# A change to a kernel

A Trainium2 kernel in raw Bass. Each change is traced through the code before it is run; then its result is given, and at the end why.

## The inputs

From the reference program:

~~~python
D_MODEL = 1024
BATCH = 1
SEQ = 256
DEPTH = 1
RET_HEADS = 4
RET_QK_DIM = 128
RET_V_DIM = 256
RET_CHUNK = 128
RET_QK_W = RET_HEADS * RET_QK_DIM
RET_V_W = RET_HEADS * RET_V_DIM
NA_HEADS = 8
NA_HEAD_DIM = 64
NA_W = NA_HEADS * NA_HEAD_DIM
GRID_W = 64
NA_WIN_ROWS = 8
NA_WIN_COLS = 16
NA_Q_BLOCK_COLS = 16
NA_K_BLOCK_COLS = 32
NA_REL_ROWS = 2 * NA_WIN_ROWS - 1
NA_REL_COLS = 2 * NA_WIN_COLS - 1
D_FF = 2816
RMS_EPS = 1e-6
ROPE_BASE = 10000.0
NEG_INF = -1e30
MIX_SPLITS = (RET_QK_W, RET_QK_W, RET_V_W, RET_V_W, NA_W, NA_W, NA_W, D_MODEL, D_MODEL)
MIX_IN_W = sum(MIX_SPLITS)
DEPTH_2 = 2
N_MIXERS = 2
N_A = (DEPTH_2 + 1) // 2
N_B = DEPTH_2 // 2
WIDTH = 3 * D_MODEL // 2
LRU_HEADS = 12
LRU_BLOCK = WIDTH // LRU_HEADS
CONV_A = 4
CONV_B = 3
LRU_C = 8.0
NORM_EPS = 1e-6
_drawn_inputs = setup_inputs
def setup_inputs(seed=0):
    out = dict(first_inputs(seed))
    for name, value in second_inputs(seed + 1).items():
        if name != "x":
            out[name + "_2"] = value
    return out
def setup_inputs(seed=0):
    import zlib
    import numpy as np
    out = dict(_drawn_inputs(seed))
    spreads = {}
    factors = {'na_rel_bias': 8.0,
     'ffn2_post_norm': 3.031,
     'norm_g_2': 3.491,
     'a_conv_b_2': 3.123,
     'a_gate_b_2': 8.0,
     'final_g_2': 2.836}
    for name, (base, spread) in spreads.items():
        noise = np.random.default_rng([zlib.crc32(name.encode()), seed]).standard_normal(out[name].shape)
        drawn = base * np.exp(spread * noise) if base else spread * noise
        out[name] = __import__('jax').numpy.asarray(drawn.astype(out[name].dtype))
    for name, factor in factors.items():
        out[name] = (out[name] * factor).astype(out[name].dtype)
    return out
~~~

## The kernel

This version passes the check below. Parts that the changes do not touch are left out, as marked.

~~~python
from contextlib import ExitStack
import numpy as np
import concourse.bass as bass
from concourse import mybir
F32 = mybir.dt.float32
F32R = mybir.dt.float32r
ALU = mybir.AluOpType
ACT = mybir.ActivationFunctionType
P = 128
S = 256
T = S // P
DM = 1024
KD = DM // P
FF = 2816
W2 = 1536
CH = W2 // P
RH, RQ, RV = 4, 128, 256
NH, ND = 8, 64
GW, GR = 64, S // 64
WIN = 16
REL_R, REL_C = 15, 31
EPS = 1e-6
BIG = 1e30
UNIT = 512
GROUP = 4 * UNIT
RING = 6
STAGES = [("f1_in", 22), ("f1_out", 11), ("mix_in", 26), ("na_out", 2), ("ret_out", 4), ("mix_out", 4),
          ("f2_in", 22), ("f2_out", 11), ("a_in", 12), ("a_out", 6), ("b_in", 24), ("b_out", 6)]
NG = sum(n for _, n in STAGES)
FIRST_GROUP = {name: sum(n for _, n in STAGES[:i]) for i, (name, _) in enumerate(STAGES)}
GROUPS = dict(STAGES)
ACC_READERS = {"f1_in": "V" * 11, "f1_out": "V", "mix_in": "AAAVVAAVVAAAA", "na_out": "V", "mix_out": "V",
               "f2_in": "V" * 11, "f2_out": "V", "a_in": "AA", "a_out": "V", "b_in": "V" * 12, "b_out": "V"}
ACC_ORDER = "".join(ACC_READERS.values())
FIRST_ACC = {}
for _name in ACC_READERS:
    FIRST_ACC[_name] = sum(len(v) for k, v in ACC_READERS.items() if k in FIRST_ACC)
FILL_COUNTS = [("t0", 4), ("f1_in", 11), ("t1", 4), ("nq", 2), ("nk", 2), ("rq", 2), ("rk", 2), ("rs", 4), ("rp", 4),
               ("yna", 2), ("yret", 4), ("merged", 4), ("t2", 4), ("f2_in", 11), ("t3", 4),
               ("a_in", 4), ("t4", 4), ("b_in", 12)]
FIRST_FILL = {name: sum(n for _, n in FILL_COUNTS[:i]) for i, (name, _) in enumerate(FILL_COUNTS)}
SPLIT_COUNTS = [("t0", 4), ("f1_in", 11), ("t1", 4), ("yna", 2), ("yret", 4), ("merged", 4), ("t2", 4),
                ("f2_in", 11), ("t3", 4), ("gate", 6), ("t4", 4), ("b_in", 12)]
FIRST_SPLIT = {name: sum(n for _, n in SPLIT_COUNTS[:i]) for i, (name, _) in enumerate(SPLIT_COUNTS)}
A_STRAIGHT, A_PAIRS = 4, 8
RELEASE = []
# ... lines 47 to 57 left out
NORMS = [(0, False, 0.0, None), (1, True, 0.5, "f1_out"), (2, True, 1.0, "mix_out"), (3, True, 0.5, "f2_out"),
         (4, False, 1.0, "a_out"), (5, False, 1.0, "b_out")]
NEXT_GROUP = [FIRST_GROUP[name] for name in ("f1_in", "mix_in", "f2_in", "a_in", "b_in")] + [NG]
class Chain:
    def __init__(self, engine, semaphore):
        self.engine, self.semaphore, self.base, self.n = engine, semaphore, 0, 0
    def __call__(self, instruction):
        instruction.then_inc(self.semaphore, 1)
        self.n += 1
        self.engine.wait_ge(self.semaphore, self.base + self.n)
def build(nc, weights, x_in, gains, ident_in, rot_in, colmask_in, dist_in, decay_in, lam_in, bias_in, gate_w_in,
          gate_b_in, conv_a_in, conv_ab_in, conv_b_in, out):
    with ExitStack() as ctx:
        base = nc.sbuf_base + (-nc.sbuf_base) % 32
        cursor = [base]
        def at(name, shape, dt, offset):
            return nc.alloc_sbuf_tensor_at(name, shape, dt, offset=offset)
        def sb(name, shape, dt=F32):
            size = 4 * int(np.prod(shape[1:]))
            size += -size % 32
            tensor = at(name, shape, dt, cursor[0])
            cursor[0] += size
            return tensor
        def sem(name):
            return ctx.enter_context(nc.semaphore(name))
        w_lo = at("w_lo", [P, RING, GROUP], F32R, cursor[0])
        raw = sb("raw", [P, RING, GROUP])
        w_hi = sb("w_hi", [P, RING, GROUP], F32R)
        xT_hi = sb("xT_hi", [P, KD, S], F32R)
        xT_lo = sb("xT_lo", [P, KD, S], F32R)
# ... lines 88 to 114 left out
        area = cursor[0] + (base - cursor[0]) % 1024
        temp_at = nc.sbuf_usable_end - 4 * T * DM - 64
        temp_at = temp_at() if callable(temp_at) else temp_at
        temp_at -= temp_at % 32
        assert temp_at - area >= 67584, temp_at - area
        tmp = at("tmp", [P, T, DM], F32, temp_at)
        hT_hi = at("hT_hi", [P, FF // P, S], F32R, area)
        hT_lo = at("hT_lo", [P, FF // P, S], F32R, area + 22528)
# ... lines 123 to 128 left out
        yretT_lo = at("yretT_lo", [P, KD, S], F32R, area + 8192)
        rqT = at("rqT", [P, RH, S], F32, area + 16384)
        rkT = at("rkT", [P, RH, S], F32, area + 20480)
        m_ret = at("m_ret", [P, T, DM], F32, area + 16384)
        rv = at("rv", [P, T, RH * RV], F32, area + 24576)
        ynaT_hi = at("ynaT_hi", [P, NH // 2, S], F32R, area + 24576)
        ynaT_lo = at("ynaT_lo", [P, NH // 2, S], F32R, area + 28672)
        decay = at("decay", [P, RH, T, S], F32, area + 32768)
        m_na = at("m_na", [P, T, DM], F32, area + 32768)
        y_ret = at("y_ret", [P, T, RH * RV], F32, area + 40960)
        y_na = at("y_na", [P, T, NH * ND], F32, area + 49152)
        stage = at("stage", [P, T, 512], F32, area + 53248)
        rot_b = at("rot_b", [P, T, 512], F32, area + 57344)
        dist = at("dist", [P, 2, T, S], F32, temp_at + 4096)
        bias_raw = at("bias_raw", [P, 2, GR, GW], F32, area + 61440)
        bias_m = at("bias_m", [P, 2, GR, GW], F32, area + 63488)
        neg_s = at("neg_s", [P, 2, S], F32, area + 65536)
        prob = at("prob", [P, 2, S], F32, temp_at)
        probT = at("probT", [P, 2, T, P], F32, temp_at + 2048)
        u = at("u", [P, CH, S], F32, area)
        ri = at("ri", [P, CH, 2, S], F32, area + 12288)
        av = at("av", [P, CH, S], F32, area + 36864)
        gate_w = at("gate_w", [P, CH, 2, P], F32, area + 51200)
        a_stage = [at("a_stage0", [P, T, 512], F32, area + 63488), at("a_stage1", [P, T, 512], F32, temp_at)]
        yg = at("yg", [P, 4, 512], F32, temp_at)
        yT_hi = at("yT_hi", [P, CH, S], F32R, area + 51200)
        yT_lo = at("yT_lo", [P, CH, S], F32R, area + 12288)
        b_gate = at("b_gate", [P, T, 256], F32, area)
        b_prod = at("b_prod", [P, 2, T, 256], F32, area + 2048)
        b_conv = at("b_conv", [P, S], F32, area + 6144)
        b_y = at("b_y", [P, 2, S], F32, area + 7168)
        acc = ctx.enter_context(nc.psum_tensor("acc", [P, T, 2, UNIT], F32))
        aux = ctx.enter_context(nc.psum_tensor("aux", [P, 4, UNIT], F32))
        landed = [sem(f"landed{i}") for i in range(RING)]
        half_landed, half_hi, half_lo = sem("half_landed"), sem("half_hi"), sem("half_lo")
        hi_done = sem("hi_done")
        lo_done = sem("lo_done")
        group_used = sem("group_used")
        acc_full = [sem(f"acc_full{t}") for t in range(T)]
        acc_free_act = [sem(f"acc_free_act{t}") for t in range(T)]
        acc_free_dve = [sem(f"acc_free_dve{t}") for t in range(T)]
        gate_ready = [sem(f"gate_ready{t}") for t in range(T)]
        bank_full = sem("bank_full")
        bank_hi = sem("bank_hi")
        bank_free = sem("bank_free")
        consts_in = sem("consts_in")
        x_landed = [sem(f"x_landed{t}") for t in range(T)]
        ident_landed = sem("ident_landed")
        gain0_landed = sem("gain0_landed")
# ... lines 178 to 215 left out
        pair_taken = sem("pair_taken")
        gate_tanh_ready = sem("gate_tanh_ready")
        q_ready = sem("q_ready")
        y_low = sem("y_low")
        mult_ready = sem("mult_ready")
        yg_ready = sem("yg_ready")
        b_y_ready = sem("b_y_ready")
        stored = sem("stored")
        def wait_acc_free(pe, t, n):
            a = ACC_ORDER[:n].count("A")
            v = n - a
            if a:
                pe.wait_ge(acc_free_act[t], a)
            if v:
                pe.wait_ge(acc_free_dve[t], v)
        def act_frees(t, instruction):
            instruction.then_inc(acc_free_act[t], 1)
        def pair_bank(b):
            return acc[:, b % 4 // 2, b % 2]
        block = ctx.enter_context(nc.Block())
        @block.sync
        def _(sp):
            sp.dma_start(x[:, 0, :], x_in[0:P, :]).then_inc(x_landed[0], 16)
            sp.dma_start(gain_pre[:], gains[0:1, :].partition_broadcast(P)).then_inc(gain0_landed, 16)
            for g in range(RING):
                if g == 0:
                    sp.dma_start(raw[:, 0, 0:GROUP // 2], weights[0][:, 0:GROUP // 2]).then_inc(half_landed, 16)
                    sp.dma_start(raw[:, 0, GROUP // 2:], weights[0][:, GROUP // 2:]).then_inc(landed[0], 16)
                else:
                    sp.dma_start(raw[:, g, :], weights[g]).then_inc(landed[g], 16)
                if g == 1:
                    sp.dma_start(x[:, 1, :], x_in[P:2 * P, :]).then_inc(x_landed[1], 16)
            for g in range(RING, NG):
                kind, n = RELEASE[g - RING]
                sp.wait_ge({"used": group_used, "acc": acc_full[1], "ret": ret_acc_full, "pair": pair_full}[kind], n)
                sp.dma_start(raw[:, g % RING, :], weights[g]).then_inc(landed[g % RING], 16)
            for t in range(T):
                for h in range(2):
# ... lines 254 to 258 left out
        def _(pool):
# ... lines 260 to 264 left out
            def load_gains(n, post, pre):
                if post is not None:
                    pool.dma_start(gain_post[:], gains[post:post + 1, :].partition_broadcast(P)).then_inc(gains_in, 16)
                pool.dma_start(gain_pre[:], gains[pre:pre + 1, :].partition_broadcast(P)).then_inc(gains_in, 16)
# ... lines 269 to 275 left out
            def load_bias(s):
                t, h = s // NH, s % NH
                if s >= 2:
                    pool.wait_ge(bias_ready, s - 1)
                for r in range(2):
                    first = GR - 1 - 2 * t - r
                    pool.dma_start(bias_raw[r * GW:(r + 1) * GW, s % 2], bias_in[:, h, first:first + GR, :])\
                        .then_inc(bias_in_s[s % 2], 16)
# ... lines 284 to 293 left out
            def mask_bias(s):
                pool.wait_ge(bias_in_s[s % 2], 32 * (s // 2 + 1))
                if s == 0:
                    pool.wait_ge(consts_in, 16 * 8)
                if s >= 2:
                    pool.wait_ge(s_reduced, s - 1)
                g.tensor_tensor(bias_m[:, s % 2], bias_raw[:, s % 2],
                                colmask[:].unsqueeze(1).to_broadcast([P, GR, GW]), ALU.add).then_inc(bias_ready, 1)
                if s + 2 < T * NH:
                    load_bias(s + 2)
            mask_bias(0)
            mask_bias(1)
            for n in range(2 * T):
                t = n % T
                pool.wait_ge(acc_free_dve[t], ACC_ORDER[:FIRST_ACC["mix_in"] + 4 + n // T].count("V"))
                g.tensor_tensor(stage[:, t], stage[:, t], rot_b[:, t], ALU.add).then_inc(rot_done, 1)
                mask_bias(n + 2)
            for s in range(2 * T + 2, T * NH):
# ... lines 312 to 318 left out
            def input_gates(chunks):
                for ch in chunks:
                    pool.wait_ge(g_taken, ch + 1)
                    step(g.tensor_tensor(ri[:, ch, 1], ri[:, ch, 1], u[:, ch], ALU.mult))
                    g.tensor_tensor(ri[:, ch, 1], ri[:, ch, 1], u[:, ch], ALU.add).then_inc(iu_ready, 1)
            input_gates(range(CH))
            pool.wait_ge(xn_ready, 20)
            load_gains(5, None, 8)
        @block.scalar
        def _(act):
# ... lines 329 to 331 left out
            def round_group(g):
                act.wait_ge(landed[g % RING], 16 * (g // RING + 1))
                a.activation(w_hi[:, g % RING], raw[:, g % RING], ACT.Copy).then_inc(hi_done, 1)
            def round_to(n):
                while split[0] < min(n, NG):
                    round_group(split[0])
                    split[0] += 1
            def take_hi(stage_name, n, dst, bank, source=None, scale=1.0):
                act.wait_ge(bank_full, FIRST_FILL[stage_name] + n + 1)
                a.activation(dst, source if source is not None else aux[:, bank], ACT.Copy, scale=scale)\
                    .then_inc(bank_hi, 1)
            def norm(n, post, factor, stage_name):
                def root(t, which):
                    c = which * 2 + t
                    step(a.activation(tmp[:, t], acc[:, t] if which == 0 else x[:, t], ACT.Square,
                                      accum_out=sumsq[:, c:c + 1]))
                    a.activation(std[:, c:c + 1], sumsq[:, c:c + 1], ACT.Sqrt, bias=eps1[:], scale=1.0 / DM)\
                        .then_inc(post_std if which == 0 else pre_std, 1)
                def first(t):
                    if post:
                        act.wait_ge(acc_full[t], FIRST_ACC[stage_name] + 1)
                        root(t, 0)
                def second(t):
                    if post:
                        act.wait_ge(x_ready, 2 * (n - 1) + t + 1)
                    elif n:
                        act.wait_ge(acc_free_dve[t], ACC_ORDER[:FIRST_ACC[stage_name] + 1].count("V"))
                    else:
                        act.wait_ge(x_landed[t], 16)
                    root(t, 1)
                def parts(t):
                    if n == 5:
                        return
                    for h in range(2):
                        take_hi(f"t{n}", 2 * t + h, xT_hi[:, 4 * h:4 * h + 4, t * P:(t + 1) * P], 2 * t + h,
                                source=aux[:, 2 * t + h].rearrange("p (c q) -> p c q", c=4))
                after = NEXT_GROUP[n]
                if n == 0:
                    second(0)
                    parts(0)
                    act.wait_ge(half_landed, 16)
                    a.activation(w_hi[:, 0, 0:GROUP // 2], raw[:, 0, 0:GROUP // 2], ACT.Copy).then_inc(half_hi, 1)
                    act.wait_ge(landed[0], 16)
                    a.activation(w_hi[:, 0, GROUP // 2:], raw[:, 0, GROUP // 2:], ACT.Copy).then_inc(hi_done, 1)
                    split[0] = 1
                    round_to(2)
# ... lines 378 to 390 left out
            def load_sqrt():
                a.activation(spare[:], zero[:], ACT.Sqrt).then_inc(sqrt_loaded, 1)
                loads[0] += 1
                act.wait_ge(sqrt_loaded, loads[0])
# ... lines 395 to 401 left out
            def swiglu(which, normed):
# ... lines 403 to 405 left out
                def silu(j, par, t):
                    act.wait_ge(acc_full[t], c0 + 1 + j)
                    if not (isinstance(j, int) and j == 0 and prods0 == 0):
                        act.wait_ge(acc_free_dve[t], prods0 + j)
                    a.activation(silu_g[:, t], acc[:, t, par, 0:256], ACT.Silu).then_inc(gate_ready[t], 1)
                def hidden_hi(j, par):
                    act.wait_ge(bank_full, f0 + 1 + j)
                    dst = hT_hi[:, bass.ds(2 * j, 2), :] if not isinstance(j, int) else hT_hi[:, 2 * j:2 * j + 2, :]
                    a.activation(dst, aux[:, par].rearrange("p (c q) -> p c q", c=2), ACT.Copy).then_inc(bank_hi, 1)
                def column(j, par, rounds):
                    rounds()
                    silu(j, par, 0)
                    if not (isinstance(j, int) and j == 0):
                        hidden_hi(j - 1, 1 - par)
                    silu(j, par, 1)
# ... lines 421 to 444 left out
            def exp_step(s):
                act.wait_ge(s_reduced, s + 1)
                if s >= 2:
                    act.wait_ge(pT_full, s - 1)
                a.activation(prob[:, s % 2], neg_s[:, s % 2], ACT.Exp, bias=neg_max[:, s:s + 1], scale=-1.0,
                             accum_out=prob_sum[:, s:s + 1]).then_inc(p_ready, 1)
            def ret_squares(h):
                act.wait_ge(bank_full, FIRST_FILL["rp"] + h + 1)
                for t in range(T):
                    i = a.activation(rot_b[:, t, 0:RV], aux[:, 0, t * RV:(t + 1) * RV], ACT.Square,
                                     accum_out=ret_sumsq[:, t, h:h + 1])
                    if t == 0:
                        step(i)
                    else:
                        i.then_inc(ret_sq, 1)
                act.wait_ge(ret_sq, h + 1)
            for c in range(13):
                for t in range(T):
# ... lines 463 to 467 left out
                    if c < 2:
                        if c:
                            act.wait_ge(bank_full, FIRST_FILL["nq"] + t + 1)
                        i = a.activation(stage[:, t], source, ACT.Copy, scale=ND ** -0.5 if c == 0 else 1.0)
                        act_frees(t, i)
                    elif c == 2:
                        act_frees(t, a.activation(nv[:, t], source, ACT.Copy))
                    elif c in (5, 6):
                        act_frees(t, a.activation(rv[:, t, (c - 5) * 512:(c - 4) * 512], source, ACT.Copy))
                    elif c in (7, 8):
                        i = a.activation(y_ret[:, t, (c - 7) * 512:(c - 6) * 512], source, ACT.Tanh, scale=0.5)
                        i.then_inc(gate_ready[t], 1)
                    elif c >= 9:
                        dst, col = (m_ret, c - 9) if c < 11 else (m_na, c - 11)
                        act_frees(t, a.activation(dst[:, t, col * 512:(col + 1) * 512], source, ACT.Tanh, scale=0.5))
                    if 3 <= slot < 3 + RH:
                        h = slot - 3
# ... lines 485 to 490 left out
                    if slot == 22:
                        a.activation(ret_std[:], ret_sumsq[:], ACT.Sqrt, bias=eps4[:], scale=4.0 / RV)\
                            .then_inc(ret_std_s, 1)
                    if slot == 24:
# ... lines 495 to 504 left out
            for t in range(T):
                for h in range(2):
                    take_hi("merged", 2 * t + h, xT_hi[:, 4 * h:4 * h + 4, t * P:(t + 1) * P], 2 * t + h,
                            source=aux[:, 2 * t + h].rearrange("p (c q) -> p c q", c=4), scale=0.5)
                if t == 0:
                    round_to(FIRST_GROUP["mix_out"] + 4)
# ... lines 511 to 515 left out
            def conv_start(f):
                if f < A_STRAIGHT:
                    act.wait_ge(bank_full, f0 + f + 1)
                else:
                    act.wait_ge(pair_full, f - A_STRAIGHT + 1)
                source = aux[:, f % 2] if f < A_STRAIGHT else pair_bank(f - A_STRAIGHT)
                for k in range(2):
                    ch = 2 * f + k
                    a.activation(u[:, ch], source[:, k * S:(k + 1) * S], ACT.Identity,
                                 bias=conv_ab[:, ch:ch + 1], scale=conv_a[:, ch, 3:4]).then_inc(conv_head, 1)
            def gates_of(ch):
                act.wait_ge(g_full, ch + 1)
                for k in range(2):
                    i = a.activation(ri[:, ch, k], aux[:, 2 + ch % 2, k * S:(k + 1) * S],
                                     ACT.Tanh if k else ACT.Sigmoid, bias=gate_b[:, ch, k:k + 1],
                                     scale=0.5 if k else 1.0)
                    if k == 1:
                        i.then_inc(g_taken, 1)
            def exp_tanh(ch):
                act.wait_ge(g_taken, ch + 1)
                a.activation(av[:, ch], ri[:, ch, 0], ACT.Exp, scale=lrate[:, ch:ch + 1]).then_inc(et_ready, 1)
                a.activation(ri[:, ch, 0], ri[:, ch, 0], ACT.Tanh, scale=lrate_half[:, ch:ch + 1]).then_inc(et_ready, 1)
            def gated_hi(n):
                act.wait_ge(yg_ready, n + 1)
                a.activation(yT_hi[:, 2 * n:2 * n + 2, :], yg[:, n % 4].rearrange("p (c q) -> p c q", c=2), ACT.Copy)\
                    .then_inc(bank_hi, 1)
            def root(m):
                act.wait_ge(et_ready, 8 * (m + 1))
                a.activation(ri[:, 4 * m:4 * m + 4, 0], ri[:, 4 * m:4 * m + 4, 0], ACT.Sqrt,
                             bias=zero[:], scale=-1.0).then_inc(mult_ready, 1)
            def stage_columns(c, t):
                act.wait_ge(acc_full[t], c0 + c + 1)
                act_frees(t, a.activation(a_stage[c][:, t], acc[:, t, c], ACT.Copy))
            def gate_tanh(p):
                act.wait_ge(pair_full, p + 3)
                if p >= 4:
                    act.wait_ge(y_low, p - 3)
                a.activation(yg[:, p % 4], pair_bank(p + 2), ACT.Tanh, scale=0.5).then_inc(gate_tanh_ready, 1)
            a_out = FIRST_GROUP["a_out"]
            round_to(g0 + 4)
            stage_columns(0, 0)
            round_to(g0 + 5)
            stage_columns(1, 0)
            round_to(g0 + 6)
            stage_columns(0, 1)
            round_to(g0 + 7)
            stage_columns(1, 1)
            conv_start(0)
            conv_start(1)
            round_to(g0 + 8)
            conv_start(2)
            conv_start(3)
            conv_start(4)
            gates_of(0)
            gates_of(1)
            round_to(g0 + 9)
            gates_of(2)
            gates_of(3)
            round_to(g0 + 10)
            conv_start(5)
            gates_of(4)
            gates_of(5)
            round_to(g0 + 11)
            gates_of(6)
            gates_of(7)
            gate_tanh(0)
            gates_of(8)
            gates_of(9)
            round_to(g0 + 12)
            gates_of(10)
            gates_of(11)
            for ch in range(4):
                exp_tanh(ch)
            gate_tanh(1)
            for ch in range(4, CH):
                exp_tanh(ch)
            gate_tanh(2)
            for four in range(3):
                root(four)
            round_to(a_out + 2)
            gate_tanh(3)
            gated_hi(0)
            gated_hi(1)
            gate_tanh(4)
            round_to(a_out + 3)
            gated_hi(2)
            gated_hi(3)
            gate_tanh(5)
            round_to(a_out + 4)
            gated_hi(4)
            gated_hi(5)
            round_to(a_out + 6)
            round_to(FIRST_GROUP["b_in"] + 1)
            load_sqrt()
            norm(*NORMS[4])
            g0, c0, f0 = FIRST_GROUP["b_in"], FIRST_ACC["b_in"], FIRST_FILL["b_in"]
            prods0 = ACC_ORDER[:c0].count("V")
            def b_gates(j, par, t):
                act.wait_ge(acc_full[t], c0 + 1 + j)
                act.wait_ge(acc_free_dve[t], prods0 + j)
                a.activation(b_gate[:, t, 0:P], acc[:, t, par, 2 * P:3 * P], ACT.Silu).then_inc(gate_ready[t], 1)
                a.activation(b_gate[:, t, P:2 * P], acc[:, t, par, 3 * P:4 * P], ACT.Copy).then_inc(gate_ready[t], 1)
            def b_hi(j, par):
                act.wait_ge(b_y_ready, 1 + j)
                dst = yT_hi[:, j, :] if isinstance(j, int) else yT_hi[:, bass.ds(j, 1), :].rearrange("p a q -> p (a q)")
                a.activation(dst, b_y[:, par], ACT.Copy).then_inc(bank_hi, 1)
            def b_column(j, par, rounds):
                rounds()
                b_gates(j, par, 0)
                if not (isinstance(j, int) and j == 0):
                    b_hi(j - 1, 1 - par)
                b_gates(j, par, 1)
# ... lines 628 to 642 left out
        def _(dve):
            v = nc.vector
            step = Chain(dve, dve_step)
            split = [0]
            def low_group(g, slot):
                dve.wait_ge(hi_done, g + 1)
                v.tensor_tensor(w_lo[:, slot], raw[:, slot], w_hi[:, slot].bitcast(F32), ALU.subtract)\
                    .then_inc(lo_done, 1)
            def low_to(n):
                while split[0] < min(n, NG):
                    low_group(split[0], split[0] % RING)
                    split[0] += 1
            def low_half(g, half):
                assert split[0] == g
                slot, part = g % RING, slice(half * GROUP // 2, (half + 1) * GROUP // 2)
                if g == 0 and half == 0:
                    dve.wait_ge(half_hi, 1)
                else:
                    dve.wait_ge(hi_done, g + 1)
                i = v.tensor_tensor(w_lo[:, slot, part], raw[:, slot, part], w_hi[:, slot, part].bitcast(F32),
                                    ALU.subtract)
                if half:
                    i.then_inc(lo_done, 1)
                    split[0] += 1
                elif g == 0:
                    i.then_inc(half_lo, 1)
            def take_lo(stage_name, q, dst, hi, source, scale=None):
                dve.wait_ge(bank_hi, FIRST_SPLIT[stage_name] + q + 1)
                if scale is None:
                    i = v.tensor_tensor(dst, source, hi.bitcast(F32), ALU.subtract)
                else:
                    i = v.scalar_tensor_tensor(dst, source, scale, hi.bitcast(F32), ALU.mult, ALU.subtract)
                i.then_inc(bank_free, 1)
            def norm(n, post, factor, stage_name):
# ... lines 677 to 743 left out
                def up(j, par, t):
                    dve.wait_ge(gate_ready[t], gate0 + 1 + j)
                    if not (isinstance(j, int) and j < 2):
                        dve.wait_ge(bank_full, f0 - 1 + j)
                    v.tensor_tensor(prod[:, par, t], acc[:, t, par, 256:512], silu_g[:, t], ALU.mult)\
                        .then_inc(acc_free_dve[t], 1)
                def hidden_lo(j, par):
                    chunks = slice(2 * j, 2 * j + 2) if isinstance(j, int) else bass.ds(2 * j, 2)
                    dve.wait_ge(bank_hi, q0 + 1 + j)
                    v.tensor_tensor(hT_lo[:, chunks, :], aux[:, par].rearrange("p (c q) -> p c q", c=2),
                                    hT_hi[:, chunks, :].bitcast(F32), ALU.subtract).then_inc(bank_free, 1)
                def column(j, par, lows):
                    lows()
                    up(j, par, 0)
                    if not (isinstance(j, int) and j == 0):
                        hidden_lo(j - 1, 1 - par)
                    up(j, par, 1)
# ... lines 761 to 782 left out
            def copy_fill(name, n, copies):
                dve.wait_ge(bank_full, FIRST_FILL[name] + n + 1)
                for k, (dst, src) in enumerate(copies):
                    i = v.tensor_copy(dst, src)
                i.then_inc(bank_free, 1)
            def heads_of(bank):
                return aux[:, bank].rearrange("p (c q) -> p c q", c=4)
            def rotate(t, par, n):
                source = acc[:, t, par].rearrange("p (h s i) -> p h s i", h=RH, s=2)
                turned = rot_b[:, t].rearrange("p (h s i) -> p h s i", h=RH, s=2)
                v.tensor_tensor(stage[:, t].rearrange("p (a i) -> p a i", a=2 * RH),
                                acc[:, t, par].rearrange("p (a i) -> p a i", a=2 * RH),
                                rot[:, t, 0:1].to_broadcast([P, 2 * RH, 64]), ALU.mult)
                v.tensor_tensor(turned[:, :, 0], source[:, :, 1], rot[:, t, 2:3].to_broadcast([P, RH, 64]), ALU.mult)
                i = v.tensor_tensor(turned[:, :, 1], source[:, :, 0], rot[:, t, 1:2].to_broadcast([P, RH, 64]),
                                    ALU.mult)
                i.then_inc(acc_free_dve[t], 1)
# ... lines 800 to 901 left out
            for t in range(T):
                dve.wait_ge(acc_full[t], FIRST_ACC["na_out"] + 1)
                dve.wait_ge(acc_free_act[t], ACC_ORDER[:FIRST_ACC["na_out"]].count("A"))
                v.scalar_tensor_tensor(m_na[:, t], m_na[:, t], 1.0, acc[:, t].rearrange("p h n -> p (h n)"),
                                       ALU.add, ALU.mult).then_inc(acc_free_dve[t], 1)
            for t in range(T):
                dve.wait_ge(acc_free_dve[t], ACC_ORDER[:FIRST_ACC["na_out"] + 1].count("V"))
# ... lines 909 to 911 left out
                for h in range(2):
                    part = slice(h * 512, (h + 1) * 512)
                    step(v.scalar_tensor_tensor(m_ret[:, t, part], m_ret[:, t, part], 1.0, aux[:, 2 * t + h],
                                                ALU.add, ALU.mult))
                    v.tensor_tensor(m_ret[:, t, part], m_ret[:, t, part], m_na[:, t, part], ALU.add)\
                        .then_inc(merged_ready, 1)
                if t == 0:
# ... lines 919 to 921 left out
                for h in range(2):
                    cols, chunks = slice(t * P, (t + 1) * P), slice(4 * h, 4 * h + 4)
                    take_lo("merged", 2 * t + h, xT_lo[:, chunks, cols], xT_hi[:, chunks, cols], heads_of(2 * t + h),
                            scale=0.5)
            norm(*NORMS[2])
            swiglu("f2")
            norm(*NORMS[3])
            g0, c0, f0 = FIRST_GROUP["a_in"], FIRST_ACC["a_in"], FIRST_FILL["a_in"]
            def conv_rest(f):
                dve.wait_ge(conv_head, 2 * f + 2)
                source = aux[:, f % 2] if f < A_STRAIGHT else pair_bank(f - A_STRAIGHT)
                for lag in (1, 2, 3):
                    for k in range(2):
                        ch = 2 * f + k
                        i = v.scalar_tensor_tensor(u[:, ch, lag:], source[:, k * S:(k + 1) * S - lag],
                                                   conv_a[:, ch, 3 - lag:4 - lag], u[:, ch, lag:], ALU.mult, ALU.add)
                        if k == 1 and lag < 3:
                            step(i)
                i.then_inc(bank_free if f < A_STRAIGHT else pair_taken, 1)
            def with_rate(m):
                four = slice(4 * m, 4 * m + 4)
                dve.wait_ge(et_ready, 8 * m + 8)
                dve.wait_ge(iu_ready, 4 * m + 4)
                v.scalar_tensor_tensor(ri[:, four, 1], av[:, four], 1.0, ri[:, four, 1], ALU.add, ALU.mult)\
                    .then_inc(q_ready, 1)
            def scans(m):
                four = slice(4 * m, 4 * m + 4)
                dve.wait_ge(mult_ready, m + 1)
                dve.wait_ge(q_ready, m + 1)
                step(v.scalar_tensor_tensor(ri[:, four, 1], ri[:, four, 1], 0.5, ri[:, four, 0], ALU.mult, ALU.mult))
                for ch in range(4 * m, 4 * m + 4):
                    i = v.tensor_tensor_scan(u[:, ch], av[:, ch], ri[:, ch, 1], 0.0, ALU.mult, ALU.add)
                step(i)
            def gate_product(p):
                dve.wait_ge(gate_tanh_ready, p + 1)
                v.scalar_tensor_tensor(yg[:, p % 4], yg[:, p % 4], 1.0, pair_bank(p + 2), ALU.add, ALU.mult)\
                    .then_inc(pair_taken, 1)
            def gated(n):
                dve.wait_ge(pair_taken, n + 3)
                v.scalar_tensor_tensor(yg[:, n % 4], yg[:, n % 4], 0.5,
                                       u[:, 2 * n:2 * n + 2].rearrange("p c q -> p (c q)"), ALU.mult, ALU.mult)\
                    .then_inc(yg_ready, 1)
            def gated_lo(n):
                dve.wait_ge(bank_hi, FIRST_SPLIT["gate"] + n + 1)
                v.tensor_tensor(yT_lo[:, 2 * n:2 * n + 2].rearrange("p c q -> p (c q)"), yg[:, n % 4],
                                yT_hi[:, 2 * n:2 * n + 2].rearrange("p c q -> p (c q)").bitcast(F32), ALU.subtract)\
                    .then_inc(y_low, 1)
            a_out = FIRST_GROUP["a_out"]
            low_to(g0 + 7)
            conv_rest(0)
            conv_rest(1)
            low_to(g0 + 8)
            conv_rest(2)
            conv_rest(3)
            conv_rest(4)
            low_to(g0 + 9)
            conv_rest(5)
            low_to(g0 + 10)
            gate_product(0)
            low_to(g0 + 12)
            with_rate(0)
            gate_product(1)
            with_rate(1)
            with_rate(2)
            gate_product(2)
            scans(0)
            gated(0)
            gated(1)
            low_to(a_out + 1)
            scans(1)
            gated_lo(0)
            gated_lo(1)
            gated(2)
            low_to(a_out + 2)
            gate_product(3)
            gated(3)
            scans(2)
            gate_product(4)
            gated(4)
            gated_lo(2)
            gated_lo(3)
            low_to(a_out + 3)
            gate_product(5)
            gated(5)
            gated_lo(4)
            gated_lo(5)
            low_to(a_out + 6)
            low_to(FIRST_GROUP["b_in"] + 1)
            norm(*NORMS[4])
            g0, c0, f0, q0 = FIRST_GROUP["b_in"], FIRST_ACC["b_in"], FIRST_FILL["b_in"], FIRST_SPLIT["b_in"]
            gate0 = GATES_F2 + 11
            def b_products(j, par, t):
                dve.wait_ge(gate_ready[t], j * 2 + (gate0 + 2))
                if not (isinstance(j, int) and j < 2):
                    dve.wait_ge(bank_full, f0 - 1 + j)
                v.tensor_tensor(b_prod[:, par, t], acc[:, t, par, 0:2 * P], b_gate[:, t], ALU.mult)\
                    .then_inc(acc_free_dve[t], 1)
            def tap(j, k):
                if isinstance(j, int):
                    return conv_b[:, j, k:k + 1]
                return conv_b[:, bass.ds(j, 1), k:k + 1].rearrange("p a b -> p (a b)")
            def b_short_conv(j, par):
                dve.wait_ge(bank_full, f0 + 1 + j)
                if not (isinstance(j, int) and j == 0):
                    dve.wait_ge(b_y_ready, j)
                p = aux[:, par, S:2 * S]
                step(v.tensor_scalar(b_conv[:], p, tap(j, 2), None, ALU.mult))
                step(v.scalar_tensor_tensor(b_conv[:, 1:], p[:, 0:S - 1], tap(j, 1), b_conv[:, 1:], ALU.mult, ALU.add))
                step(v.scalar_tensor_tensor(b_conv[:, 2:], p[:, 0:S - 2], tap(j, 0), b_conv[:, 2:], ALU.mult, ALU.add))
                v.tensor_tensor(b_y[:, par], aux[:, par, 0:S], b_conv[:], ALU.mult).then_inc(b_y_ready, 1)
            def b_lo(j, par):
                dve.wait_ge(bank_hi, q0 + 1 + j)
                one = (slice(j, j + 1) if isinstance(j, int) else bass.ds(j, 1))
                v.tensor_tensor(yT_lo[:, one, :].rearrange("p a q -> p (a q)"), b_y[:, par],
                                yT_hi[:, one, :].rearrange("p a q -> p (a q)").bitcast(F32), ALU.subtract)\
                    .then_inc(bank_free, 1)
            def b_column(j, par, lows):
                lows()
                b_products(j, par, 0)
                if not (isinstance(j, int) and j == 0):
                    b_short_conv(j - 1, 1 - par)
                b_products(j, par, 1)
                if not (isinstance(j, int) and j == 0):
                    b_lo(j - 1, 1 - par)
# ... lines 1046 to 1061 left out
        def _(pe):
            m = nc.tensor
            def product(dst, hi, lo, k, t, slot, unit, first, last):
                cols = slice(t * P, (t + 1) * P)
                w = slice(unit * UNIT, (unit + 1) * UNIT)
                m.matmul(dst, hi[:, k, cols], w_hi[:, slot, w], start=first, stop=False)
                m.matmul(dst, hi[:, k, cols], w_lo[:, slot, w], start=False, stop=False)
                return m.matmul(dst, lo[:, k, cols], w_hi[:, slot, w], start=False, stop=last)
            def column_tile(g, par, t, before_half=None):
                for half in range(2):
# ... lines 1072 to 1078 left out
                    for unit in range(4):
                        if by_halves and unit == 2:
                            pe.wait_ge(lo_done, 1)
                        i = product(acc[:, t, par], xT_hi, xT_lo, 4 * half + unit, t, (g + half) % RING, unit,
                                    half == 0 and unit == 0, half == 1 and unit == 3)
                    if t == 1 and half == 0:
                        i.then_inc(group_used, 1)
                i.then_inc(acc_full[t], 1)
            def wait_operand(fills):
                pe.wait_ge(bank_free, fills)
# ... lines 1089 to 1102 left out
            def acc_target(t, half):
                return acc[:, t, half]
            def norm_transposes(n):
                def run(t):
                    for h in range(2):
                        pe.wait_ge(xn_ready, 4 * n + 2 * t + h + 1)
                        if FIRST_FILL[f"t{n}"]:
                            pe.wait_ge(bank_free, FIRST_FILL[f"t{n}"])
                        for c in range(4):
                            i = m.transpose(aux[:, 2 * t + h, c * P:(c + 1) * P],
                                            tmp[:, t, (4 * h + c) * P:(4 * h + c + 1) * P], ident[:])
                        i.then_inc(bank_full, 1)
                return run
# ... lines 1116 to 1135 left out
                def operand(t):
                    return lambda half: wait_operand(FIRST_FILL[f"t{n}"] + 2 * t + half + 1)
# ... lines 1138 to 1140 left out
                def first_half(half):
                    if half and n == 0:
                        run(1)
                    operand(0)(half)
# ... lines 1145 to 1160 left out
                def hidden_transposes(j, par):
                    for t in range(T):
                        pe.wait_ge(acc_free_dve[t], prods0 + 1 + j)
                    pe.wait_ge(bank_free, f0 if isinstance(j, int) and j < 2 else f0 - 1 + j)
                    for c in range(2):
                        for t in range(T):
                            i = m.transpose(aux[:, par, c * S + t * P:c * S + (t + 1) * P],
                                            prod[:, par, t, c * P:(c + 1) * P], ident[:])
                    i.then_inc(bank_full, 1)
                def column(j, par):
                    for t in range(T):
                        pe.wait_ge(acc_free_dve[t], n_dve - 1 + j)
                        column_tile(g0 + 2 * j, par, t)
                        if t == 0:
                            hidden_transposes(j - 1, 1 - par)
# ... lines 1176 to 1179 left out
                def wait_chunk(g):
                    pe.wait_ge(bank_free, f0 + g + 1)
# ... lines 1182 to 1186 left out
            def transposes(bank, source, n_free):
                pe.wait_ge(bank_free, n_free)
                for c in range(4):
                    i = m.transpose(aux[:, bank, c * P:(c + 1) * P], source[:, c * P:(c + 1) * P], ident[:])
                i.then_inc(bank_full, 1)
            def scores(s):
                t, h = s // NH, s % NH
                if s:
                    pe.wait_ge(s_reduced, s)
                else:
                    pe.wait_ge(bank_free, FIRST_FILL["nk"] + 2)
                m.matmul(aux[:, 1, 0:S], nqT[h % 2][:, h // 2, t * P:(t + 1) * P], nkT[:, h // 2, :],
                         start=True, stop=True).then_inc(s_full, 1)
            def prob_transposes(s):
                pe.wait_ge(p_ready, s + 1)
                if s:
                    pe.wait_ge(pT_copied, s)
                for k in range(T):
                    i = m.transpose(aux[:, 2, k * P:(k + 1) * P], prob[:, s % 2, k * P:(k + 1) * P], ident[:])
                i.then_inc(pT_full, 1)
            def attend(s):
                pe.wait_ge(pT_copied, s + 1)
                if s:
                    pe.wait_ge(o_taken, s)
                h = s % NH
                for k in range(T):
                    i = m.matmul(aux[:, 3, 0:ND], probT[:, s % 2, k, :], nv[:, k, h * ND:(h + 1) * ND],
                                 start=k == 0, stop=k == T - 1)
                i.then_inc(o_full, 1)
# ... lines 1216 to 1277 left out
            def aux_target(t, half):
                return aux[:, 2 * t + half]
            def merged_transposes(t):
                for h in range(2):
                    pe.wait_ge(merged_ready, 2 * t + h + 1)
                    bank = 2 * t + h
                    for c in range(4):
                        i = m.transpose(aux[:, bank, c * P:(c + 1) * P],
                                        m_ret[:, t, (4 * h + c) * P:(4 * h + c + 1) * P], ident[:])
                    i.then_inc(bank_full, 1)
# ... lines 1288 to 1304 left out
            def staged_transposes(c):
                for t in range(T):
                    wait_acc_free(pe, t, c0 + c + 1)
                for f in (2 * c, 2 * c + 1):
                    pe.wait_ge(bank_free, f0 + max(0, f - 1))
                    for j in range(2):
                        for t in range(T):
                            col = (2 * (f % 2) + j) * P
                            i = m.transpose(aux[:, f % 2, j * S + t * P:j * S + (t + 1) * P],
                                            a_stage[c][:, t, col:col + P], ident[:])
                    i.then_inc(bank_full, 1)
            def lru_gates(ch):
                if ch < 8:
                    pe.wait_ge(bank_free, f0 + ch // 2 + 1)
                else:
                    pe.wait_ge(pair_taken, ch // 2 - 3)
                if ch >= 2:
                    pe.wait_ge(g_taken, ch - 1)
                if ch == 0:
                    pe.wait_ge(gate_w_in_s, 16)
                for k in range(2):
                    i = m.matmul(aux[:, 2 + ch % 2, k * S:(k + 1) * S], gate_w[:, ch, k], u[:, ch], start=True, stop=True)
                i.then_inc(g_full, 1)
# ... lines 1328 to 1354 left out
            pe.wait_ge(g_taken, CH)
            out_stage("a_out", yT_hi, yT_lo, CH, lambda n: pe.wait_ge(y_low, n + 1), lambda: None, 4,
                      free=lambda t: pe.wait_ge(pair_taken, 6 + 2 * t))
            g0, c0, f0 = FIRST_GROUP["b_in"], FIRST_ACC["b_in"], FIRST_FILL["b_in"]
            n_dve = ACC_ORDER[:c0].count("V")
            def b_transposes(j, par):
                for t in range(T):
                    pe.wait_ge(acc_free_dve[t], n_dve + 1 + j)
                if isinstance(j, int) and j < 2:
                    pe.wait_ge(bank_free, f0)
                else:
                    pe.wait_ge(b_y_ready, j - 1)
                for k in range(2):
                    for t in range(T):
                        i = m.transpose(aux[:, par, k * S + t * P:k * S + (t + 1) * P],
                                        b_prod[:, par, t, k * P:(k + 1) * P], ident[:])
                i.then_inc(bank_full, 1)
            def b_column(j, par):
                for t in range(T):
                    pe.wait_ge(acc_free_dve[t], n_dve - 1 + j)
                    column_tile(g0 + 2 * j, par, t)
                    if t == 0:
                        b_transposes(j - 1, 1 - par)
            first_columns(4, "b_in")
            b_transposes(0, 0)
            for j in range(2, 12):
                b_column(j, j % 2)
            out_stage("b_out", yT_hi, yT_lo, CH, lambda n: pe.wait_ge(bank_free, f0 + 2 * n + 2),
                      lambda: b_transposes(11, 1))
def _stream(inputs):
    def columns(w, order):
        w = w.reshape(KD, P, -1)[:, :, order]
        w = w.reshape(2, 4, P, order.shape[0], UNIT).transpose(3, 0, 2, 1, 4)
        return w.reshape(-1, P, GROUP)
    def pairs(w, order):
        w = w.reshape(KD, P, -1)[:, :, order]
        return w.transpose(2, 1, 0, 3).reshape(-1, P, GROUP)
    def rows(w):
        return w.reshape(-1, 2, P, DM).transpose(0, 2, 1, 3).reshape(-1, P, GROUP)
    def blocks(parts, width, at):
        each = at[1] // width
        return np.array([[p * at[1] + b * width + i for p in parts for i in range(width)] for b in range(each)])
# ... lines 1397 to 1411 left out
def _bias_windows(rel):
    rows = rel[:, REL_R // 2 - (GR - 1):REL_R // 2 + GR]
    padded = np.pad(rows, ((0, 0), (0, 0), (GW - 1 - REL_C // 2, GW - 1 - REL_C // 2)))
    return np.stack([padded[:, :, GW - 1 - c:2 * GW - 1 - c] for c in range(GW)])
def _by_chunk(v):
    v = np.asarray(v)
    return np.moveaxis(v.reshape(v.shape[:-1] + (CH, P)), (-1, -2), (0, 1))
def kernel(**inputs):
# ... lines 1420 to 1453 left out
    for name, value in arrays.items():
        arrays[name] = np.ascontiguousarray(value)
        args[name] = nc.dram_tensor(name, arrays[name].shape, F32, kind="ExternalInput").ap()
    args["out"] = nc.dram_tensor("out", (S, DM), F32, kind="ExternalOutput").ap()
# ... lines 1458 to 1461 left out
~~~

## The check

Each version is built for the chip and then run in the instruction-level simulator with its race detector on. The run must end, and the outputs must be finite and agree with the reference within bounds. A version can fail by a data race, a semaphore race, a deadlock, NaN or inf, wrong values, a read of memory that it has not written, or a refusal by the build. The simulator fills memory that was never written with NaN and refuses most reads of bytes that still belong to an earlier tile. The race detector takes semaphore waits and drains, with what follows from them, as order. Queue order serves between TensorE's matmuls and transposes, except in the row-tile case below; on another engine it does not order a compute instruction's write after an earlier compute instruction's read, whatever the distance. It also counts as data races, when nothing orders them, two engines on one PSUM bank and 32-partition quadrant, reads included; two matmuls from different row tiles of one tiling mode into one bank and quadrant; and two Pool instructions in which different Q7 cores both read or both write the same 16 partitions, the cores being counted from each operand's start partition. A wait on an engine's compute instruction covers its earlier compute instructions. Most reads of SBUF or PSUM bytes last written under another tensor's name are refused, padding included.

## Change 1, to the kernel above

~~~diff
--- before.py
+++ after.py
@@ -150,7 +150,9 @@
         av = at("av", [P, CH, S], F32, area + 36864)
         gate_w = at("gate_w", [P, CH, 2, P], F32, area + 51200)
         a_stage = [at("a_stage0", [P, T, 512], F32, area + 63488), at("a_stage1", [P, T, 512], F32, temp_at)]
-        yg = at("yg", [P, 4, 512], F32, temp_at)
+        yg_0 = at("yg_0", [P, 4, 512], F32, temp_at)
+        yg_4 = at("yg_4", [P, 2, 512], F32, area + 63488)
+        yg = [yg_0[:, n] for n in range(4)] + [yg_4[:, n] for n in range(2)]
         yT_hi = at("yT_hi", [P, CH, S], F32R, area + 51200)
         yT_lo = at("yT_lo", [P, CH, S], F32R, area + 12288)
         b_gate = at("b_gate", [P, T, 256], F32, area)
@@ -537,7 +539,7 @@
                 a.activation(ri[:, ch, 0], ri[:, ch, 0], ACT.Tanh, scale=lrate_half[:, ch:ch + 1]).then_inc(et_ready, 1)
             def gated_hi(n):
                 act.wait_ge(yg_ready, n + 1)
-                a.activation(yT_hi[:, 2 * n:2 * n + 2, :], yg[:, n % 4].rearrange("p (c q) -> p c q", c=2), ACT.Copy)\
+                a.activation(yT_hi[:, 2 * n:2 * n + 2, :], yg[n].rearrange("p (c q) -> p c q", c=2), ACT.Copy)\
                     .then_inc(bank_hi, 1)
             def root(m):
                 act.wait_ge(et_ready, 8 * (m + 1))
@@ -548,9 +550,7 @@
                 act_frees(t, a.activation(a_stage[c][:, t], acc[:, t, c], ACT.Copy))
             def gate_tanh(p):
                 act.wait_ge(pair_full, p + 3)
-                if p >= 4:
-                    act.wait_ge(y_low, p - 3)
-                a.activation(yg[:, p % 4], pair_bank(p + 2), ACT.Tanh, scale=0.5).then_inc(gate_tanh_ready, 1)
+                a.activation(yg[p], pair_bank(p + 2), ACT.Tanh, scale=0.5).then_inc(gate_tanh_ready, 1)
             a_out = FIRST_GROUP["a_out"]
             round_to(g0 + 4)
             stage_columns(0, 0)
@@ -592,15 +592,15 @@
             gate_tanh(2)
             for four in range(3):
                 root(four)
-            round_to(a_out + 2)
             gate_tanh(3)
             gated_hi(0)
             gated_hi(1)
             gate_tanh(4)
+            split[0] += 2
             round_to(a_out + 3)
+            gate_tanh(5)
             gated_hi(2)
             gated_hi(3)
-            gate_tanh(5)
             round_to(a_out + 4)
             gated_hi(4)
             gated_hi(5)
@@ -954,18 +954,23 @@
                 step(i)
             def gate_product(p):
                 dve.wait_ge(gate_tanh_ready, p + 1)
-                v.scalar_tensor_tensor(yg[:, p % 4], yg[:, p % 4], 1.0, pair_bank(p + 2), ALU.add, ALU.mult)\
+                v.scalar_tensor_tensor(yg[p], yg[p], 1.0, pair_bank(p + 2), ALU.add, ALU.mult)\
                     .then_inc(pair_taken, 1)
             def gated(n):
                 dve.wait_ge(pair_taken, n + 3)
-                v.scalar_tensor_tensor(yg[:, n % 4], yg[:, n % 4], 0.5,
+                v.scalar_tensor_tensor(yg[n], yg[n], 0.5,
                                        u[:, 2 * n:2 * n + 2].rearrange("p c q -> p (c q)"), ALU.mult, ALU.mult)\
                     .then_inc(yg_ready, 1)
             def gated_lo(n):
                 dve.wait_ge(bank_hi, FIRST_SPLIT["gate"] + n + 1)
-                v.tensor_tensor(yT_lo[:, 2 * n:2 * n + 2].rearrange("p c q -> p (c q)"), yg[:, n % 4],
+                v.tensor_tensor(yT_lo[:, 2 * n:2 * n + 2].rearrange("p c q -> p (c q)"), yg[n],
                                 yT_hi[:, 2 * n:2 * n + 2].rearrange("p c q -> p (c q)").bitcast(F32), ALU.subtract)\
                     .then_inc(y_low, 1)
+            def both_parts(g):
+                assert split[0] == g
+                dve.wait_ge(landed[g % RING], 16 * (g // RING + 1))
+                v.tensor_copy(w_hi[:, g % RING], raw[:, g % RING]).then_inc(hi_done, 1)
+                low_to(g + 1)
             a_out = FIRST_GROUP["a_out"]
             low_to(g0 + 7)
             conv_rest(0)
@@ -979,30 +984,31 @@
             low_to(g0 + 10)
             gate_product(0)
             low_to(g0 + 12)
+            both_parts(a_out)
             with_rate(0)
             gate_product(1)
             with_rate(1)
+            both_parts(a_out + 1)
             with_rate(2)
             gate_product(2)
             scans(0)
             gated(0)
             gated(1)
-            low_to(a_out + 1)
+            gate_product(3)
             scans(1)
             gated_lo(0)
             gated_lo(1)
+            gate_product(4)
             gated(2)
-            low_to(a_out + 2)
-            gate_product(3)
             gated(3)
+            gate_product(5)
             scans(2)
-            gate_product(4)
-            gated(4)
             gated_lo(2)
             gated_lo(3)
             low_to(a_out + 3)
-            gate_product(5)
+            gated(4)
             gated(5)
+            low_to(a_out + 4)
             gated_lo(4)
             gated_lo(5)
             low_to(a_out + 6)
~~~

### Trace

1. Hunks in order.
   - `yg` splits into `yg_0` (4 slots at `temp_at`) and `yg_4` (2 slots at `area + 63488`), with a list `yg` of six entries.
   - `gated_hi` reads `yg[n]`.
   - `gate_tanh` writes `yg[p]` and loses its wait on `y_low`.
   - ACT order: `round_to(a_out + 2)` goes, `split[0] += 2` comes in before `round_to(a_out + 3)`, and `gate_tanh(5)` moves ahead of `gated_hi(2)`.
   - `gate_product`, `gated` and `gated_lo` use `yg[n]`. New `both_parts(g)` makes DVE write `w_hi` and increment `hi_done`.
   - DVE order: `both_parts(a_out)`, `both_parts(a_out + 1)`, earlier gate products, `gated(4)` later, an added `low_to(a_out + 4)`.

2. Space. `yg_4` is 2 * 512 * 4 = 4096 bytes, from area+63488 to area+67584. The assert guarantees `temp_at - area >= 67584`, so it stops at or before `temp_at`. Below it, `yT_hi` and `gate_w` each take 12288 bytes from 51200 and end exactly at 63488. `u` ends at 12288, `ri` at 36864, `av` at 49152. Only `a_stage0` shares those bytes in this phase, with the same extent.

3. Does `gate_tanh(4)` overwrite `a_stage0` while PE still reads it? The readers are `staged_transposes(0)`, for fills 0 and 1. `conv_start(0)` and `conv_start(1)` on ACT wait `bank_full` at f0+1 and f0+2, which those transposes raise, long before `gate_tanh(4)` on the same engine. ACT's own `stage_columns` writes precede those transposes. Every reader is therefore covered.

4. Does anything read `yg_4` bytes under a wrong name? `gate_tanh(4)` writes all 512 columns of slot 0 and `gate_tanh(5)` all of slot 1, both as `yg_4`. `gate_product(4)` waits `gate_tanh_ready >= 5` and `gate_product(5)` waits 6. The later `gated`, `gated_hi` and `gated_lo` use the same list entry. Each entry is a [P, 512] view, so `rearrange("p (c q) -> p c q", c=2)` still gives [P, 2, 256].

5. The removed `y_low` wait protected reuse of slots 0 and 1 by p = 4 and 5. With six separate slots no tanh overwrites an earlier one. The next writer over `yg_0` is `tmp` in `norm(4)`. ACT's `second(t)` waits `acc_free_dve[t]` at the a_out count; that release comes from DVE after `gated_lo(5)` in its program, and a wait on it covers earlier DVE instructions. The reuse is ordered.

6. Numbers of the split lists. DVE `low_to(g0 + 12)` leaves `split[0] = a_out`, since a_in has 12 groups. `both_parts(a_out)` passes its assert and leaves a_out+1; the second call leaves a_out+2. ACT is at a_out after `round_to(g0 + 12)`, nothing rounds until `split[0] += 2`, then `round_to(a_out + 3)` rounds group a_out+2. Each group is rounded once.

7. `hi_done` now has two incrementers. Could an ACT increment meet the wait meant for a DVE copy? Before `both_parts(a_out)`, DVE waited `hi_done >= a_out`, so all ACT increments up to group g0+11 have arrived. The copy makes a_out+1, the second makes a_out+2. ACT's next increment is group a_out+2, behind `gated_hi(0)`, which waits `yg_ready >= 1`. That comes from `gated(0)`, placed after `both_parts(a_out + 1)` on DVE, and covers it. The increments have one total order: ACT, DVE, DVE, ACT. The wait of `low_group` for a_out+1 or a_out+2 can only be met by its own copy.

8. Copy followed by subtraction on DVE. The Trainium skill's Vector page warns that a same-engine read after write is not safe without a semaphore. `low_group` waits `hi_done >= g + 1`, raised by the copy itself, before reading `w_hi` and writing `w_lo` over `raw`. That closes both the read of `w_hi` and the overwrite of bytes the copy read.

9. Is the destination slot free? The copy waits `landed[g % RING]` at 16 * (g // RING + 1). That load was issued after SP waited for the release of group g-6: g0+6 (pair 2) and g0+7 (pair 3). The `RELEASE` entries are left out; the load itself already overwrites `w_lo` bytes PE reads. So landed data follows the old matmuls, and through `lo_done` the earlier DVE read too. The copy is SBUF to SBUF, fp32 to F32R. DVE already writes F32R in its subtractions; whatever this conversion rounds to, the low part is computed from the stored high part. The Trainium skill does not say how DVE rounds F32R.

10. Can DVE block for ever in the early copies? Group a_out's predecessor is pair 2, and `gate_product(0)` already required `gate_tanh(0)`, which waits `pair_full >= 3`. Group a_out+1's predecessor is pair 3, and `gate_product(1)` required `pair_full >= 4`. Both loads need nothing DVE has yet to do.

11. ACT against DVE after that. `gate_tanh(2)` and `gate_tanh(3)` need `pair_full` 5 and 6, so banks freed by `conv_rest(4)` and `conv_rest(5)`. `gate_tanh(4)` and `gate_tanh(5)` need 7 and 8, so banks freed by gate products 0 and 1, plus weights up to g0+11, made low before `both_parts(a_out)`.
    - DVE: gp2, scans(0), gated(0), gated(1), gp3 (ACT's `gate_tanh(3)` stands before `gated_hi(0)`).
    - scans(1), then `gated_lo(0)` and `gated_lo(1)` wait for `gated_hi(0)` and `gated_hi(1)`, which need only gated(0) and gated(1).
    - gp4 needs `gate_tanh(4)`, just after `gated_hi(1)`. gated(2) and gated(3) follow.
    - gp5 needs `gate_tanh(5)`, behind `round_to(a_out + 3)`; that load reuses g0+8, pair 4, already consumed.
    - `gated_lo(2)` and `gated_lo(3)` need `gated_hi(2)` and `gated_hi(3)`, whose `yg_ready` 3 and 4 exist.
    - `low_to(a_out + 4)` needs ACT's group a_out+3, placed before `gated_hi(4)`, so no cycle appears. `gated_lo(4)` follows gated(4).

12. Data counts on DVE. `pair_taken` is 2 after the convolutions, then gp0 to gp5 give 3 to 8; `gated(n)` waits n+3, exactly its own product. gated(2) and gated(3) read `u` chunks 4 to 7 after scans(1); gated(4) and gated(5) read 8 to 11 after scans(2). Each scan group ends in `step(i)`. PE's `free` waits 6 for acc t=0 (pairs 4 and 5) and 8 for t=1 (pairs 6 and 7), which still match.

13. `yT_lo` lies over `ri`: chunk pair n covers `ri` chunk n. The last use of `ri` 0 to 3 is scans(0), of 4 and 5 scans(1), both ended by a step before the matching `gated_lo`. scans(2) reads chunks 8 to 11, beyond the end of `yT_lo` at 24576. `yT_hi` over `gate_w` starts after ACT passed `g_full` 12. PSUM banks stay exclusive, since each product waits for the tanh of its own bank.

14. Weighing. Left-out parts include `out_stage`, `norm` and `RELEASE`, and nothing printed makes them depend on which engine rounds a group. The riskiest new access is the DVE write of `w_hi` with the shared `hi_done`; ACT's `act.wait_ge(yg_ready, n + 1)` in `gated_hi(0)` closes it. No fault was found, and the forecast is that the version passes.

Verdict before the run: it passes the check (chance of passing: 88 in 100).

### Result

The version passed the check. It also gave the right result on a Trainium2 chip.

## Why change 1 passed

A near version deadlocked:

~~~text
DeadlockException: Deadlock detected!
simulate(): machine quiescent with 20 timeline(s) still parked — deadlock:
  core 0 I-1383: parked on SemWait { wait: SyncWait { sync_type: semaphore, id: 172, ant_name: Some("yg_ready"), wait_mode: sem_ge_imm, wait_value: Some(1), wait_reg: None }, receive_overhead_ns: 8 }
  core 0 I-2552: parked on SemWait { wait: SyncWait { sync_type: semaphore, id: 109, ant_name: Some("hi_done"), wait_mode: sem_ge_imm, wait_value: Some(114), wait_reg: None }, receive_overhead_ns: 7 }
[cut]
~~~

From that version to this one:

~~~diff
--- before.py
+++ after.py
@@ -582,4 +582,5 @@
             gates_of(8)
             gates_of(9)
+            round_to(g0 + 12)
             gates_of(10)
             gates_of(11)
~~~

The easiest break is the handover of rounding from ACT to DVE. `split[0] += 2` assumes that ACT's counter already stands at `a_out`. Here `g0` is 102 and `a_out` is 114, so ACT must have rounded group 113 first; `round_to(g0 + 12)` after `gates_of(9)` does that. DVE's `low_to(g0 + 12)` then finds `hi_done` at 114, and the two `both_parts` calls bring it to 116. ACT moves from 114 to 116 and rounds group 116 next.

The near version lacks that line. ACT's counter stays at 113 and it runs on to `gated_hi(0)`, parked on `yg_ready` 1. DVE parks in `low_group` for group 113, `dve.wait_ge(hi_done, g + 1)`, value 114. `gated(0)`, which raises `yg_ready`, stands behind that wait. The two printed parked waits are this cycle; the message names no engines, but semaphores and values fit only these lines.

Before change 1, the removed `round_to(a_out + 2)`, placed ahead of `gated_hi(0)`, would still have rounded group 113 (not run). The rule comes from the code: each group needs one rounder whose increment does not depend on anything that stands behind that wait on the waiter.

The trace in hindsight. The forecast was right. Step 6 decided it: "ACT is at a_out after `round_to(g0 + 12)`", which is the line the near version lacks; steps 7 and 11 carried the order on. Recounted: `hi_done` 114, 115, 116, then ACT's 117; `pair_taken` 6 after `gate_product(3)` and 8 after `gate_product(5)`; `yT_lo` ends at 24576. Step 9 rested on the left-out `RELEASE` and on the left-out TensorE code that fills the pairs, and step 5 on the left-out part of `norm`. The result settles those doubts for the checker, and settles that the build takes the DVE copy from `raw` into F32R `w_hi`. The chip gave the right result in its own run.

To carry over. When work on numbered groups moves to another engine and a counter is advanced by hand, check the counter's value on arrival. Check also that every group has exactly one rounder, issued before any wait that depends on that group's consumer.
